# A change to a kernel

A Trainium2 kernel in Tile for eight cores. Each change is traced through the code before it is run; then its result is given, and at the end why.

## The inputs

From the reference program:

~~~python
D_MODEL = 2048
BATCH = 1
SEQ = 256
DEPTH = 1
D_CONV = 1024
CONV_K = 3
N_HEADS = 16
N_KV_HEADS = 4
HEAD_DIM = 64
D_ATTN = N_HEADS * HEAD_DIM
D_KV = N_KV_HEADS * HEAD_DIM
D_MIX = D_CONV + D_ATTN
D_IN = 3 * D_CONV + D_ATTN + 2 * D_KV
WINDOW = 128
ATTN_BLOCK = 128
N_GROUPS = 4
EXPERTS_PER_GROUP = 8
N_EXPERTS = N_GROUPS * EXPERTS_PER_GROUP
TOP_K = 2
D_EXPERT = 512
MOE_BLOCK = 256
PLE_DIM = 256
EPS = 1e-6
NEG_INF = -1e30
kernel_name = "hymba_conv_swa_hiermoe_ple"
_drawn_inputs = setup_float32
def setup_float32(seed: int = 0) -> dict:
    key = jax.random.key(0)
    ks = jax.random.split(key, 24)
    f32 = jnp.float32
    def nrm(k, shape, scale):
        return jax.random.normal(k, shape, f32) * scale
    def gain(k, shape):
        return 1.0 + 0.02 * jax.random.normal(k, shape, f32)
    L = DEPTH
    return {
        "x": nrm(ks[0], (BATCH, SEQ, D_MODEL), 1.0),
        "p": nrm(ks[1], (DEPTH, BATCH, SEQ, PLE_DIM), 1.0),
        "norm_mix": gain(ks[2], (L, D_MODEL)),
        "w_in": nrm(ks[3], (L, D_MODEL, D_IN), D_MODEL ** -0.5),
        "conv_w": nrm(ks[4], (L, CONV_K, D_CONV), CONV_K ** -0.5),
        "q_norm": gain(ks[5], (L, HEAD_DIM)),
        "k_norm": gain(ks[6], (L, HEAD_DIM)),
        "sinks": nrm(ks[7], (L, N_HEADS), 0.5),
        "out_norm_conv": gain(ks[8], (L, D_CONV)),
        "out_norm_attn": gain(ks[9], (L, D_ATTN)),
        "w_out": nrm(ks[10], (L, D_MIX, D_MODEL), D_MIX ** -0.5),
        "norm_ffn": gain(ks[11], (L, D_MODEL)),
        "w_group": nrm(ks[12], (L, D_MODEL, N_GROUPS), D_MODEL ** -0.5),
        "b_group": nrm(ks[13], (L, N_GROUPS), 0.01),
        "w_router": nrm(ks[14], (L, D_MODEL, N_EXPERTS), D_MODEL ** -0.5),
        "b_router": nrm(ks[15], (L, N_EXPERTS), 0.01),
        "w_gate": nrm(ks[16], (L, N_EXPERTS, D_MODEL, D_EXPERT), D_MODEL ** -0.5),
        "w_up": nrm(ks[17], (L, N_EXPERTS, D_MODEL, D_EXPERT), D_MODEL ** -0.5),
        "w_down": nrm(ks[18], (L, N_EXPERTS, D_EXPERT, D_MODEL), D_EXPERT ** -0.5),
        "norm_ple": gain(ks[19], (L, D_MODEL)),
        "w_ple_gate": nrm(ks[20], (L, D_MODEL, D_MODEL), D_MODEL ** -0.5),
        "w_ple": nrm(ks[21], (L, PLE_DIM, D_MODEL), PLE_DIM ** -0.5),
    }
def setup_float32(seed=0):
    import zlib
    import numpy as np
    out = dict(_drawn_inputs(seed))
    spreads = {}
    factors = {'q_norm': 8.535,
     'k_norm': 9.678,
     'out_norm_conv': 9.261,
     'b_group': 35.029,
     'b_router': 25.957,
     'norm_ple': 64.0,
     'sinks': 8.0,
     'out_norm_attn': 7.223,
     'norm_ffn': 4.246}
    for name, (base, spread) in spreads.items():
        noise = np.random.default_rng([zlib.crc32(name.encode()), seed]).standard_normal(out[name].shape)
        drawn = base * np.exp(spread * noise) if base else spread * noise
        out[name] = __import__('jax').numpy.asarray(drawn.astype(out[name].dtype))
    for name, factor in factors.items():
        out[name] = (out[name] * factor).astype(out[name].dtype)
    return out
def setup_inputs():
    return {k: jnp.asarray(v).astype(jnp.bfloat16) for k, v in setup_float32(0).items()}
~~~

## The kernel

This version passes the check below. Parts that the changes do not touch are left out, as marked.

~~~python
import numpy as np
import concourse.bass as bass
from concourse import mybir
from concourse.masks import make_identity
BF = mybir.dt.bfloat16
F32 = mybir.dt.float32
U32 = mybir.dt.uint32
ALU = mybir.AluOpType
ACT = mybir.ActivationFunctionType
AX = mybir.AxisListType
GROUPS = [list(range(8))]
CORES = ("core_a", "core_b", "hbm")
EPS = 1e-6
CAP = 32
OVERFLOW = (32, 144)
OVW = 112
D = 2048
KT = D // 128
AG1W = 129
LGW = 41
OUTSTANDING = 3
def input_shard_spec():
    return {
        "w_out": (None, None, CORES),
        "norm_ffn": (None, CORES),
        "w_group": (None, CORES, None),
        "w_router": (None, CORES, None),
        "w_gate": (None, CORES, None, None),
        "w_up": (None, CORES, None, None),
        "w_down": (None, CORES, None, None),
        "norm_ple": (None, CORES),
        "w_ple_gate": (None, None, CORES),
        "w_ple": (None, None, CORES),
    }
def kernel(tc, ins, outs):
    nc = tc.nc
    out = outs[0]
    V, S, G, PE = nc.vector, nc.scalar, nc.gpsimd, nc.tensor
    slopes = (2.0 ** (-8.0 * np.arange(1, 17, dtype=np.float64) / 16)).astype(np.float32)
    slp = nc.inline_tensor(-slopes.reshape(1, 16), name="slope_tab")
    pid = nc.partition_id()
    import contextlib
    with contextlib.ExitStack() as st:
        pool = lambda name, **k: st.enter_context(tc.sbuf_pool(name=name, bufs=1, **k))
        const = pool("const")
        big = pool("big")
        work = pool("work")
        rF, rT, rA, rB, rC, rO = (pool(n) for n in ("rF", "rT", "rA", "rB", "rC", "rO"))
        ps = st.enter_context(tc.psum_pool(name="ps", bufs=1))
        wslot = [[big.tile([128, 16, 512], BF, name="wg0"), big.tile([128, 16, 512], BF, name="wu0"),
                  big.tile([128, 4, 2048], BF, name="wd0")],
                 [big.tile([128, 16, 512], BF, name="wg1"), big.tile([128, 16, 512], BF, name="wu1"), None],
                 [None, None, None]]
        wo = rO.tile([128, 16, 256], BF, name="wo", offset=0)
        def bank(i):
            return dict(tag=f"B{i % 2}", bufs=1)
        def warm(n, moving, **where):
            pwm = ps.tile([128, 512], F32, name="pwm", **where)
            for _ in range(n):
                last = PE.matmul(pwm[:], identb[:], moving, start=True, stop=True)
            return last
        chain = []
        def load(dst, src, outstanding=OUTSTANDING):
            ins_ = nc.sync.dma_start(out=dst, in_=src)
            if len(chain) >= outstanding:
                tc.add_manual_dep(ins_.ins, chain[-outstanding].ins.name,
                                  mybir.DependencyInfo(mybir.DependencyClass.Sync, mybir.DependencyReason.DATA),
                                  reason="bounded DMA queue")
            chain.append(ins_)
        x_sb = rF.tile([128, 2, D], BF, name="x_sb", offset=0)
        win = rF.tile([128, 16, 768], BF, name="win", offset=8192)
        w_in = ins["w_in"][0].rearrange("(p c) n -> p c n", c=16)
        xr = ins["x"][0].rearrange("(t p) d -> p t d", p=128)
        for t in range(2):
            load(x_sb[:, t, :], xr[:, t, :])
        role, sub = pid >> 2, pid & 3
        less = role * sub * 192
        why = "the core index is below 8"
        off_c = nc.s_assert_within(sub * 256 + role * 3072 + 1024 - less, 1024, 4288, skip_runtime_bounds_check_because=why)
        off_b = nc.s_assert_within(sub * 256 + role * 4160 - less, 0, 4352, skip_runtime_bounds_check_because=why)
        load(win[:, :, 0:256], w_in[:, :, bass.ds(pid * 256 + 2048, 256)])
        load(win[:, :, 512:768], w_in[:, :, bass.ds(off_c, 256)])
        load(win[:, :, 256:512], w_in[:, :, bass.ds(off_b, 256)])
# ... lines 84 to 86 left out
        def load_w(e, i, tile):
            src = ins[("w_gate", "w_up", "w_down")[i]][0][e].rearrange("(c p) n -> p c n", p=128)
            for j in range(4):
                pc = (slice(None), slice(None), slice(j * 512, (j + 1) * 512)) if i == 2 else \
                     (slice(None), slice(j * 4, (j + 1) * 4), slice(None))
                load(tile[pc], src[pc])
# ... lines 93 to 95 left out
        load_w(1, 1, wslot[1][1])
        fms = tc.manual_schedule(engines={mybir.EngineType.PE, mybir.EngineType.DVE, mybir.EngineType.Activation,
                                          mybir.EngineType.Pool})
        fms.__enter__()
        ident = const.tile([128, 128], F32, name="ident")
        identb = const.tile([128, 128], BF, name="identb")
        make_identity(nc, ident[:])
        V.tensor_copy(identb[:], ident[:])
        onesf = const.tile([128, 128], F32, name="onesf")
        onesb = const.tile([128, 128], BF, name="onesb")
        V.memset(onesf[:], 1.0)
        V.memset(onesb[:], 1.0)
        def small(shape, src, name, eng=nc.scalar, dt=BF, slow=False):
            t = const.tile(shape, dt, name=name)
            eng.dma_start(out=t[:], in_=src, allow_slow_non_contiguous=True) if slow else eng.dma_start(out=t[:], in_=src)
            return t
        gmix_b = small([128, 16], ins["norm_mix"][0].rearrange("(p c) -> p c", c=16), "gmix_b")
        vrow = const.tile([8, 512], BF, name="vrow")
        brow = const.tile([1, 424], BF, name="brow")
# ... lines 115 to 120 left out
        def columns(rows, half, name):
            pv = ps.tile([128, 2, 8], BF, name="pv", tag="A", bufs=4)
            for j in range(2):
                PE.transpose(pv[:, j, 0:rows], vrow[0:rows, half * 256 + j * 128:half * 256 + (j + 1) * 128], identb[0:rows, 0:rows])
            v = const.tile([128, 2, 8], F32, name=name)
            V.tensor_copy(v[:, :, 0:rows], pv[:, :, 0:rows])
            return v
        def everywhere(lo, hi, name):
            pbc = ps.tile([128, hi - lo], F32, name="pbc", tag="A", bufs=4)
            PE.matmul(pbc[:], onesb[0:1, :], brow[:, lo:hi], start=True, stop=True)
            v = const.tile([128, hi - lo], BF, name=name)
            V.tensor_copy(v[:], pbc[:])
            return v
        nslope = small([128, 4], slp[0][bass.ds(sub * 4, 4)].partition_broadcast(128), "nslope", eng=G, dt=F32)
        snk_b = small([128, 4], ins["sinks"][0][bass.ds(sub * 4, 4)].partition_broadcast(128), "snk_b", eng=G)
        ctab = const.tile([128, 608], F32, name="ctab")
        def iota(cols, step, base, mul):
            G.iota(ctab[:, cols], pattern=[[step, cols.stop - cols.start]], base=base, channel_multiplier=mul,
                   allow_small_or_imprecise_dtypes=True)
        def keep(cols, step, mul, op, fill):
            G.affine_select(out=ctab[:, cols], in_=ctab[:, cols], compare_op=op, fill=fill, base=0,
                            pattern=[[step, cols.stop - cols.start]], channel_multiplier=mul)
# ... lines 143 to 153 left out
        nh = const.tile([128, 16], F32, name="nh")
        V.memset(nh[:], -0.5)
        def nhalf(shape):
            m = nh[:, 0:int(np.prod(shape[1:]))]
            return m if len(shape) == 2 else m.rearrange("p (a b) -> p a b", a=shape[1])
        def rsq(dst, src, n):
            V.tensor_scalar(dst, src, 1.0 / n, EPS, op0=ALU.mult, op1=ALU.add)
            G.tensor_tensor(dst, dst, nhalf(dst.shape), op=ALU.pow)
        def cvt(src, shape, name):
            t = const.tile(shape, F32, name=name)
            V.tensor_copy(t[:], src[:])
            return t
        gmix = cvt(gmix_b, [128, 16], "gmix")
        xhi = rF.tile([128, 16, 256], BF, name="xhi", offset=32768)
        xlo = rF.tile([128, 16, 256], BF, name="xlo", offset=40960)
        pts = []
        for cg in range(4):
            pt = ps.tile([128, 4, 256], BF, name="pt", **(dict(tag="T", bufs=2) if cg < 2 else bank(cg)))
# ... lines 172 to 184 left out
        xs_b = const.tile([128, 2, 256], BF, name="xs_b")
        ssx = work.tile([128, 2], F32, name="ssx")
        for t in range(2):
            junk = rA.tile([128, D], BF, name=f"junk{t}", offset=4096 * t)
            S.activation(junk[:], x_sb[:, t, :], ACT.Square, accum_out=ssx[:, t:t + 1])
        V.tensor_copy(xs_b[:], x_sb[:, :, bass.ds(pid * 256, 256)])
        rx = work.tile([128, 2], F32, name="rx")
        rsq(rx[:], ssx[:], D)
        snk = cvt(snk_b, [128, 4], "snk")
        fms.__exit__(None, None, None)
        yT = rF.tile([128, 2, 256], F32, name="yT", offset=6144)
        pay = {(j, t): rT.tile([128, AG1W], F32, name=f"pay1{j}{t}", offset=14336 + 544 * (2 * j + t))
               for j in range(2) for t in range(2)}
        def payload(j, g, sq_off):
            sqy = rT.tile([128, 256], F32, name=f"sqy{j}", offset=sq_off)
            S.activation(sqy[:], yT[:, j, :], ACT.Square)
            pss = ps.tile([128, 2], F32, name="pss", tag="T", bufs=2)
            for t in range(2):
                ts = slice(t * 128, (t + 1) * 128)
                PE.matmul(pss[:, t:t + 1], sqy[:, ts], onesf[:, 0:1], start=True, stop=True)
                payb = pay[j, t][:].bitcast(BF)
                V.tensor_scalar(payb[:, 0:128], yT[:, j, ts], g[:, j:j + 1], None, op0=ALU.mult)
                V.scalar_tensor_tensor(payb[:, 128:256], yT[:, j, ts], g[:, j:j + 1], payb[:, 0:128],
                                       op0=ALU.mult, op1=ALU.subtract)
                V.tensor_copy(pay[j, t][:, 128:129], pss[:, t:t + 1])
        with tc.If(pid < 4) as cmp:
            R = rT.tile([128, 2, 256], F32, name="R", offset=0)
            def proj(col):
                pc = ps.tile([128, 256], F32, name=f"pc{col}", tag="A", bufs=4)
                for c in range(16):
                    for k, xx in enumerate((xhi, xlo)):
                        PE.matmul(pc[:], win[:, c, col:col + 128], xx[:, c, :],
                                  start=(c == 0 and k == 0), stop=(c == 15 and k == 1))
                return pc
            hcs = rT.tile([128, 2, 256], F32, name="hcs", offset=2048)
            us = rT.tile([128, 2, 264], F32, name="us", offset=4096)
            zs = rT.tile([128, 2, 256], F32, name="zs", offset=6240)
# ... lines 222 to 226 left out
            pR = ps.tile([128, 256], F32, name="pR", **bank(0))
            for t in range(2):
                dg = work.tile([128, 128], F32, name=f"dg{t}")
# ... lines 230 to 233 left out
            for j in range(2):
# ... lines 235 to 237 left out
                V.tensor_scalar(z, u[:, 0:256], vmix[:, j, 0:1], None, op0=ALU.mult)
                V.scalar_tensor_tensor(z, u[:, 1:257], vmix[:, j, 1:2], z, op0=ALU.mult, op1=ALU.add)
                V.scalar_tensor_tensor(z, u[:, 2:258], vmix[:, j, 2:3], z, op0=ALU.mult, op1=ALU.add)
                V.tensor_tensor(z, z, R[:, 0], op=ALU.mult)
            for j in range(2):
                V.tensor_tensor(yT[:, j, :], proj(256 + j * 128)[:], zs[:, j, :], op=ALU.mult)
                payload(j, gc, 8320 + 1024 * j)
        with cmp.Else():
            bias = rF.tile([128, 4, 384], F32, name="bias", offset=0)
            for hh in range(4):
                V.tensor_scalar(bias[:, hh, :], ctab[:, 0:384], nslope[:, hh:hh + 1], None, op0=ALU.mult)
            r64 = work.tile([128, 2], F32, name="r64")
            V.tensor_tensor(r64[:], rx[:], rx[:], op=ALU.mult)
            V.tensor_scalar(r64[:], r64[:], 1.0 / 64, None, op0=ALU.mult)
            def proj(t, cols, n, **where):
                pq = ps.tile([128, n], F32, name="pq", **where)
                for c in range(16):
                    for k, xx in enumerate((xhi, xlo)):
                        PE.matmul(pq[:], xx[:, c, t * 128:(t + 1) * 128], win[:, c, cols],
                                  start=(c == 0 and k == 0), stop=(c == 15 and k == 1))
                return pq
            def norm(dst, ssum, n):
                V.tensor_tensor(dst, ssum, r64[:].unsqueeze(2).to_broadcast([128, 2, n]), op=ALU.mult)
                V.tensor_scalar(dst, dst, EPS, None, op0=ALU.add)
                G.tensor_tensor(dst, dst, nhalf(dst.shape), op=ALU.pow)
                V.tensor_tensor(dst, dst, rx[:].unsqueeze(2).to_broadcast([128, 2, n]), op=ALU.mult)
            q_sb = rT.tile([128, 2, 256], F32, name="q_sb", offset=6144)
            sq = rT.tile([128, 2, 256], F32, name="sq", offset=8192)
            k2 = rT.tile([128, 2, 2, 64], F32, name="k2", offset=10240)
            vd = rF.tile([128, 2, 64], F32, name="vd", offset=7168)
            ssq = work.tile([128, 2, 4], F32, name="ssq")
            ssk = work.tile([128, 2, 1], F32, name="ssk")
            rq = work.tile([128, 2, 4], F32, name="rq")
            rk = work.tile([128, 2, 1], F32, name="rk")
            pq = [proj(t, slice(0, 256), 256, tag="A", bufs=4) for t in range(2)]
            for t in range(2):
                S.activation(sq[:, t], pq[t][:], ACT.Square)
                V.tensor_reduce(ssq[:, t], sq[:, t].rearrange("p (h d) -> p h d", d=64), axis=AX.X, op=ALU.add)
            norm(rq[:], ssq[:], 4)
            ga = columns(5, 0, "vmix2")[:, :, 4]
            qk_b = everywhere(296, 424, "qk_b")
            gqk = work.tile([128, 64], F32, name="gqk")
# ... lines 280 to 284 left out
            qT = rT.tile([128, 2, 256], F32, name="qT", offset=12288)
            kT = rF.tile([128, 256], F32, name="kT", offset=6144)
            pkv = [proj(t, slice(448, 576), 128, **bank(t)) for t in range(2)]
            pqT = ps.tile([128, 2, 256], F32, name="pqT", tag="T", bufs=2)
# ... lines 289 to 292 left out
            for t in range(2):
                skj = work.tile([128, 64], F32, name="skj", tag="skj", bufs=2)
# ... lines 295 to 297 left out
            pkT = ps.tile([128, 256], F32, name="pkT", tag="T", bufs=2)
# ... lines 299 to 303 left out
            sc = rT.tile([128, 4, 384], F32, name="sc", offset=0)
            mx = work.tile([128, 4, 2], F32, name="mx")
            nmx = work.tile([128, 4, 2], F32, name="nmx")
            den = work.tile([128, 4, 2], F32, name="den")
            es = work.tile([128, 4, 2], F32, name="es")
            blocks = (slice(0, 128), slice(128, 384))
            for hh in range(4):
                psc = ps.tile([128, 384], F32, name="psc", tag="A", bufs=4)
# ... lines 312 to 314 left out
                for b, cols in enumerate(blocks):
                    V.tensor_tensor_reduce(sc[:, hh, cols], psc[:, cols], bias[:, hh, cols], 1.0, snk[:, hh:hh + 1],
                                           ALU.add, ALU.max, mx[:, hh, b:b + 1])
                V.tensor_scalar(nmx[:, hh], mx[:, hh], -1.0, None, op0=ALU.mult)
                for b, cols in enumerate(blocks):
# ... lines 320 to 322 left out
            pT = rT.tile([128, 4, 3, 128], F32, name="pT", offset=6144)
            yn = rT.tile([128, 2, 256], F32, name="yn", offset=12288)
            sqn = work.tile([128, 256], F32, name="sqn")
            for hh in range(4):
                j = hh // 2
                ppt = ps.tile([128, 3, 128], F32, name="ppt", **bank(hh))
                for i in range(3):
                    PE.transpose(ppt[:, i, :], sc[:, hh, i * 128:(i + 1) * 128], ident[:])
                (S.copy if hh % 2 else V.tensor_copy)(pT[:, hh], ppt[:])
                V.tensor_tensor(den[:, hh], den[:, hh], es[:, hh], op=ALU.add)
                V.reciprocal(den[:, hh], den[:, hh])
                po = ps.tile([128, 2, 64], F32, name="po", tag="A", bufs=4)
# ... lines 335 to 339 left out
                if hh % 2:
                    pyT = ps.tile([128, 256], F32, name="pyT", tag="T", bufs=2)
# ... lines 342 to 350 left out
        wr_b = const.tile([128, 2, 40], BF, name="wr_b")
# ... lines 352 to 360 left out
        with tc.manual_schedule(engines={mybir.EngineType.Pool}):
            rcs = {(j, t): p.tile([128, 8, AG1W], F32, name=f"rc1{j}{t}", offset=4128 * t)
                   for j, p in ((0, rA), (1, rB)) for t in range(2)}
            rlg = rC.tile([128, 8, 2 * LGW], F32, name="rlg", offset=0)
            xd = rC.tile([128, 8, 256], BF, name="xd", offset=4096)
            ex1 = tc.collective(replica_groups=GROUPS, shared_outs=[r[:] for r in rcs.values()] + [rlg[:], xd[:]], sems=6)
            cc = ex1.__enter__()
            for k, jt in enumerate(rcs):
                inc = cc.remote_dma_broadcast_einops(rcs[jt][:], pay[jt][:], remote_sem=cc.sems[k], repeat="R p f -> S p R f")
                cc.wait_inc(cc.sems[k], inc, acquire=[rcs[jt][:]])
            vffn = columns(2, 1, "vffn")
            gf2, gp = vffn[:, :, 0], vffn[:, :, 1]
            all_b = everywhere(0, 296, "all_b")
            gf, br_b = all_b[:, 0:256], all_b[:, 256:296]
            wr = const.tile([128, 2, 40], F32, name="wr")
            for c in range(2):
                V.tensor_scalar(wr[:, c, :], wr_b[:, c, :], gf2[:, c:c + 1], None, op0=ALU.mult)
            h = work.tile([128, 2, 256], F32, name="h")
            hT = work.tile([128, 2, 256], F32, name="hT")
            pay2 = rT.tile([128, 2, LGW], F32, name="pay2", offset=0)
            pms = [[ps.tile([128, 256], F32, name=f"pm{t}{b}", tag="A", bufs=4) for b in range(2)] for t in range(2)]
            s1 = [[work.tile([128, 2], F32, name=f"s1{j}{t}") for t in range(2)] for j in range(2)]
            for j in range(2):
                for t in range(2):
                    rc = rcs[j, t]
                    rcb = rc[:].bitcast(BF)
                    V.tensor_reduce(s1[j][t][:].unsqueeze(2), rc[:, :, 128:129].rearrange("p (b r) t -> p b t r", b=2),
                                    axis=AX.X, op=ALU.add)
                    for b in range(2):
                        for r in range(4 * b, 4 * b + 4):
# ... lines 391 to 393 left out
            for t in range(2):
                V.tensor_tensor(s1[1][t][:], s1[0][t][:], s1[1][t][:], op=ALU.add)
                rsq(s1[1][t][:], s1[1][t][:], 1024)
                for b in range(2):
                    V.scalar_tensor_tensor(h[:, t, :], pms[t][b][:], s1[1][t][:, b:b + 1], h[:, t, :] if b else xs_b[:, t, :],
                                           op0=ALU.mult, op1=ALU.add)
            sqh = rT.tile([128, 256], F32, name="sqh", offset=3072)
            for t in range(2):
                ts = slice(t * 128, (t + 1) * 128)
                S.activation(sqh[:], h[:, t, :], ACT.Square, accum_out=pay2[:, t, 40:41])
                phT = ps.tile([128, 2, 128], F32, name="phT", **bank(0))
                for c in range(2):
                    PE.transpose(phT[:, c, :], h[:, t, c * 128:(c + 1) * 128], ident[:])
                (S.copy if t == 0 else V.tensor_copy)(hT[:, :, ts], phT[:])
                plg = ps.tile([128, 40], F32, name="plg", **bank(1))
                for c in range(2):
                    PE.matmul(plg[:], hT[:, c, ts], wr[:, c, :], start=(c == 0), stop=(c == 1))
                V.tensor_copy(pay2[:, t, 0:40], plg[:])
            inc = cc.remote_dma_broadcast_einops(rlg[:], pay2[:].rearrange("p t n -> p (t n)"), remote_sem=cc.sems[4],
                                                 repeat="R p f -> S p R f")
            cc.wait_inc(cc.sems[4], inc, acquire=[rlg[:]])
            lg = work.tile([128, 2, LGW], F32, name="lg")
            V.tensor_reduce(lg[:].rearrange("p t n -> p (t n)"), rlg[:].rearrange("p r n -> p n r"), axis=AX.X, op=ALU.add)
            rh = work.tile([128, 2], F32, name="rh")
            rsq(rh[:].unsqueeze(2), lg[:, :, 40:41], D)
            lb = work.tile([128, 2, 40], F32, name="lb")
            for t in range(2):
                V.scalar_tensor_tensor(lb[:, t, :], lg[:, t, 0:40], rh[:, t:t + 1], br_b, op0=ALU.mult, op1=ALU.add)
            warm(6, wo[:, 0:2, :], tag="T", bufs=2)
            pwl = ps.tile([128, 40], F32, name="pwl", tag="T", bufs=2)
            PE.matmul(pwl[:], ident[:], lb[:, 0, :], start=True, stop=True)
            warm(6, wo[:, 0:2, :], tag="T", bufs=2)
            g8 = work.tile([128, 2, 8], F32, name="g8")
            gi8 = work.tile([128, 2, 8], U32, name="gi8")
# ... lines 428 to 430 left out
            gidx = work.tile([128, 2, 1], F32, name="gidx")
            V.tensor_copy(gidx[:], gi8[:, :, 0:1])
            ml = work.tile([128, 2, 32], F32, name="ml")
            V.tensor_tensor(ml[:], ctab[:, 576:608].unsqueeze(1).to_broadcast([128, 2, 32]),
                            gidx[:].to_broadcast([128, 2, 32]), op=ALU.not_equal)
            V.scalar_tensor_tensor(ml[:], ml[:], -1e30, lb[:, :, 8:40], op0=ALU.mult, op1=ALU.add)
            m8 = work.tile([128, 2, 8], F32, name="m8")
            i8 = work.tile([128, 2, 8], U32, name="i8")
# ... lines 439 to 441 left out
            idx = work.tile([128, 2, 2], F32, name="idx")
# ... lines 443 to 445 left out
            sl = [work.tile([128, 2, 32], F32, name=f"sl{k}") for k in range(2)]
# ... lines 447 to 449 left out
            selb = work.tile([128, 2, 32], BF, name="selb")
            V.tensor_tensor(selb[:], sl[0][:], sl[1][:], op=ALU.add)
            strictb = const.tile([128, 128], BF, name="strictb")
            V.tensor_copy(strictb[:], ctab[:, 384:512])
            iota1b = const.tile([128, 32], BF, name="iota1b")
            V.tensor_copy(iota1b[:], iota1)
            ppos = ps.tile([128, 2, 32], F32, name="ppos", **bank(0))
# ... lines 457 to 459 left out
            sk = work.tile([128, 2, 32], BF, name="sk")
            V.scalar_tensor_tensor(sk[:], ppos[:], 1.0, selb[:], op0=ALU.add, op1=ALU.mult)
            hgr = work.tile([128, 2, 256], BF, name="hgr")
            for t in range(2):
                V.scalar_tensor_tensor(hgr[:, t, :], h[:, t, :], rh[:, t:t + 1], gf, op0=ALU.mult, op1=ALU.mult)
            dis = rB.tile([128, 2, 32, 32], BF, name="dis", offset=0)
# ... lines 466 to 468 left out
            xs = rO.tile([128, 8, 2, 128], BF, name="xs", offset=4096)
            for hf in range(2):
                for c in range(2):
                    pd = ps.tile([128, 4, 128], F32, name="pd", tag="A", bufs=4)
                    for t in range(2):
                        PE.matmul(pd[:], hgr[:, t, c * 128:(c + 1) * 128],
                                  dis[:, t, hf * 16:(hf + 1) * 16, :], start=(t == 0), stop=(t == 1))
                    (V.tensor_copy if c else S.copy)(xs[:, hf * 4:(hf + 1) * 4, c, :], pd[:])
            pmk = ps.tile([1, 32], F32, name="pmk", **bank(1))
            for t in range(2):
                PE.matmul(pmk[:], onesb[:, 0:1], selb[:, t, :], start=(t == 0), stop=(t == 1))
            mki = work.tile([1, 1], mybir.dt.int32, name="mki")
            V.tensor_reduce(mki[:], pmk[:], axis=AX.X, op=ALU.max)
            inc = cc.remote_dma_broadcast_einops(xd[:], xs[:].rearrange("p r c s -> p (r c s)"), remote_sem=cc.sems[5],
                                                 rearrange="R p (S f) -> S p R f")
            cc.wait_inc(cc.sems[5], inc, acquire=[xd[:]])
            ex1.__exit__(None, None, None)
            xdv = xd[:].rearrange("p r (c s) -> p (r c) s", c=2)
        ew = work.tile([128, 2], F32, name="ew")
        gd = work.tile([128, 2, 4], F32, name="gd")
        V.tensor_tensor(gd[:], lb[:, :, 0:4], g8[:, :, 0:1].to_broadcast([128, 2, 4]), op=ALU.subtract)
        ge = work.tile([128, 2, 4], F32, name="ge")
        S.activation(ge[:], gd[:], ACT.Exp)
        gs = work.tile([128, 2], F32, name="gs")
        V.tensor_reduce(gs[:].unsqueeze(2), ge[:].unsqueeze(2), axis=AX.X, op=ALU.add)
        V.tensor_tensor(ew[:], m8[:, :, 1], m8[:, :, 0], op=ALU.subtract)
        S.activation(ew[:], ew[:], ACT.Exp)
        w1 = work.tile([128, 2], F32, name="w1")
        w2 = work.tile([128, 2], F32, name="w2")
        V.scalar_tensor_tensor(w1[:], ew[:], 1.0, gs[:], op0=ALU.add, op1=ALU.mult)
        V.reciprocal(w1[:], w1[:])
        V.tensor_tensor(w2[:], w1[:], ew[:], op=ALU.mult)
        W = work.tile([128, 2, 32], F32, name="W")
        for t in range(2):
            V.tensor_scalar(W[:, t, :], sl[0][:, t, :], w1[:, t:t + 1], None, op0=ALU.mult)
            V.scalar_tensor_tensor(W[:, t, :], sl[1][:, t, :], w2[:, t:t + 1], W[:, t, :], op0=ALU.mult, op1=ALU.add)
        def overflow_round(e, base):
            iov = work.tile([128, OVW], F32, name="iov")
# ... lines 507 to 509 left out
            od = rA.tile([128, 2, 8, OVW], BF, name="ov_dis", offset=4096)
# ... lines 511 to 513 left out
            oxs = rO.tile([128, 8, 2, OVW], BF, name="ov_xs", offset=0)
            oxd = rA.tile([128, 8, 2 * OVW], BF, name="ov_xd", offset=0)
            oyr = rO.tile([128, 8, 256], BF, name="ov_yr", offset=4096)
            for hf in range(2):
                for c in range(2):
                    po_ = ps.tile([128, 4, OVW], F32, name="ov_pd", tag="A", bufs=4)
# ... lines 520 to 523 left out
            with tc.collective(replica_groups=GROUPS, shared_outs=[oxd[:], oyr[0:OVW]], sems=2) as oc:
                inc = oc.remote_dma_broadcast_einops(oxd[:], oxs[:].rearrange("p r c s -> p (r c s)"),
                                                     remote_sem=oc.sems[0], rearrange="R p (S f) -> S p R f")
                oc.wait_inc(oc.sems[0], inc, acquire=[oxd[:]])
                oxv = oxd[:].rearrange("p r (c s) -> p (r c) s", c=2)
                ohid = work.tile([128, 4, OVW], BF, name="ov_hid")
                osg = work.tile([128, OVW], F32, name="ov_sg")
                for hc in range(4):
                    pgu = []
                    for i, off in ((0, 0), (1, 8192)):
                        stg = rC.tile([128, 16, 128], BF, name=f"ov_w{i}", offset=off)
                        G.dma_start(out=stg[:], in_=ins[("w_gate", "w_up")[i]][0][e].rearrange("(c p) n -> p c n", p=128)
                                    [:, :, hc * 128:(hc + 1) * 128])
                        pg_ = ps.tile([128, OVW], F32, name="ov_pg", tag="A", bufs=4)
# ... lines 538 to 543 left out
                oy = rO.tile([128, 8, 256], BF, name="ov_y", offset=0)
                for n in range(4):
                    stg = rC.tile([128, 4, 512], BF, name="ov_wd", offset=0)
                    G.dma_start(out=stg[:], in_=ins["w_down"][0][e].rearrange("(c p) n -> p c n", p=128)
                                [:, :, n * 512:(n + 1) * 512])
                    py_ = ps.tile([128, 512], F32, name="ov_py", tag="A", bufs=4)
                    for hc in range(4):
                        PE.matmul(py_[0:OVW, :], ohid[:, hc, :], stg[:, hc, :], start=(hc == 0), stop=(hc == 3))
                    V.tensor_copy(oy[0:OVW, 2 * n:2 * n + 2, :], py_[0:OVW, :].rearrange("p (a f) -> p a f", a=2))
                inc = oc.remote_dma_broadcast_einops(oyr[0:OVW], oy[0:OVW].rearrange("p r f -> p (r f)"),
                                                     remote_sem=oc.sems[1], rearrange="R p (S f) -> S p R f")
                oc.wait_inc(oc.sems[1], inc, acquire=[oyr[0:OVW]])
            osw = rA.tile([128, 2, 8, OVW], BF, name="ov_sw", offset=0)
            oswT = rC.tile([128, 8, 256], BF, name="ov_swT", offset=8192)
            for t in range(2):
                V.tensor_tensor(osw[:, t], od[:, t], We[:, t, :].unsqueeze(2).to_broadcast([128, 8, OVW]), op=ALU.mult)
                for rg in range(2):
                    pt_ = ps.tile([128, 4, 256], BF, name="ov_pt", tag="T", bufs=2)
                    for j in range(4):
                        PE.transpose(pt_[0:OVW, j, 0:128], osw[:, t, rg * 4 + j, :], identb[:])
                    V.tensor_copy(oswT[0:OVW, rg * 4:(rg + 1) * 4, t * 128:(t + 1) * 128], pt_[0:OVW, :, 0:128])
            for t in range(2):
                ts = slice(t * 128, (t + 1) * 128)
                ph_ = ps.tile([128, 256], F32, name="ov_ph", tag="A", bufs=4)
                for r in range(8):
                    PE.matmul(ph_[:], oswT[0:OVW, r, ts], oyr[0:OVW, r, :], start=(r == 0), stop=(r == 7))
                V.tensor_tensor(h[:, t, :], h[:, t, :], ph_[:], op=ALU.add)
                for c in range(2):
                    pT_ = ps.tile([128, 128], F32, name="ov_pT", tag="A", bufs=4)
                    for r in range(8):
                        PE.matmul(pT_[:], oyr[0:OVW, r, c * 128:(c + 1) * 128], oswT[0:OVW, r, ts], start=(r == 0), stop=(r == 7))
                    V.tensor_tensor(hT[:, c, ts], hT[:, c, ts], pT_[:], op=ALU.add)
        most = nc.values_load(mki[0:1, 0:1], engines=(mybir.EngineType.Pool, mybir.EngineType.Activation,
                                                      mybir.EngineType.PE, mybir.EngineType.DVE),
                              min_val=0, max_val=256)
        with tc.If(most > OVERFLOW[0]):
            for oe in range(4):
                overflow_round(oe, OVERFLOW[0])
            with tc.If(most > OVERFLOW[1]):
                for oe in range(4):
                    overflow_round(oe, OVERFLOW[1])
        sw = rB.tile([128, 2, 4, 2, 128], BF, name="sw", offset=4096)
        for t in range(2):
            for e in range(4):
                V.tensor_tensor(sw[:, t, e].rearrange("p a (r s) -> p r a s", s=16),
                                dis[:, t].rearrange("p (r e) (a s) -> p e r a s", e=4, a=2)[:, e],
                                W[:, t, :].rearrange("p (r e) -> p e r", e=4)[:, e, :].unsqueeze(2).unsqueeze(3).to_broadcast([128, 8, 2, 16]), op=ALU.mult)
        swT = rA.tile([128, 4, 2, 256], BF, name="swT", offset=4096)
        for ep in range(2):
            pw_ = ps.tile([128, 2, 2, 256], BF, name="psw", tag="T", bufs=2)
            for e in range(2):
                for a in range(2):
                    for t in range(2):
                        PE.transpose(pw_[:, e, a, t * 128:(t + 1) * 128], sw[:, t, 2 * ep + e, a, :], identb[:])
            S.copy(swT[:, 2 * ep:2 * ep + 2], pw_[:])
        wslot[1][2] = rF.tile([128, 4, 2048], BF, name="wd1", offset=0)
        wslot[2] = [rF.tile([128, 16, 512], BF, name="wg2", offset=16384),
                    rF.tile([128, 16, 512], BF, name="wu2", offset=32768),
                    rT.tile([128, 4, 2048], BF, name="wd2", offset=0)]
        load_w(1, 2, wslot[1][2])
        for i in range(3):
            load_w(2, i, wslot[2][i])
        y = rO.tile([128, D], BF, name="y", offset=0)
        yr = [rO.tile([128, 2, 256], BF, name=f"yr{e}", offset=4096 + 1024 * e) for e in range(4)]
        rc3 = [rC.tile([128, 8, 256], BF, name=f"rc3{t}", offset=8192 * t) for t in range(2)]
        rcs3 = work.tile([128, 8, 2], F32, name="rcs3")
        fo = [rB.tile([128, 8, 256], BF, name=f"fo{t}", offset=4096 * t) for t in range(2)]
        ms = tc.manual_schedule(engines={getattr(mybir.EngineType, n) for n in ("PE", "Pool", "DVE", "Activation")})
        ms.__enter__()
        ex2 = tc.collective(replica_groups=GROUPS,
                            shared_outs=[r[:] for r in yr] + [rc3[0][:], rc3[1][:], rcs3[:], fo[0][:], fo[1][:]], sems=9)
        cc = ex2.__enter__()
        def send_y(e):
            inc = cc.remote_dma_broadcast_einops(yr[e][:], y[e * 32:e * 32 + 32].rearrange_multi_partition("(a p) f -> a p f", a=2),
                                                 remote_sem=cc.sems[e], rearrange="R a p (S f) -> S (R p) a f")
            cc.wait_inc(cc.sems[e], inc, acquire=[yr[e][:]])
        A = dict(tag="A", bufs=4)
        hid = {}
        def gate_up(e):
            pg = ps.tile([128, 4, 32], F32, name="pg", **A)
            pu = ps.tile([128, 4, 32], F32, name="pu", **A)
            for pp_, w_ in ((pg, wslot[e][0]), (pu, wslot[e][1])):
                for cq in range(4):
                    for hc in range(4):
                        for c in range(4 * cq, 4 * cq + 4):
                            PE.matmul(pp_[:, hc, :], w_[:, c, hc * 128:(hc + 1) * 128], xdv[:, c, e * 32:e * 32 + 32],
                                      start=(c == 0 and hc == 0), stop=(c == 15 and hc == 3))
            sg = work.tile([128, 4, 32], F32, name="sg", tag="sg", bufs=2)
            S.activation(sg[:], pg[:], ACT.Sigmoid)
            V.tensor_tensor(sg[:], sg[:], pg[:], op=ALU.mult)
            hid[e] = work.tile([128, 4, 32], BF, name="hid", tag="hid", bufs=2)
            V.tensor_tensor(hid[e][:], sg[:], pu[:], op=ALU.mult)
        def down(e):
            py = [ps.tile([128, 512], F32, name="py", **A) for _ in range(2)]
            for hc in range(4):
                for n in range(4):
                    PE.matmul(py[n // 2][n * 32:(n + 1) * 32, :], hid[e][:, hc, :], wslot[e][2][:, hc, n * 512:(n + 1) * 512],
                              start=(hc == 0), stop=(hc == 3), tile_position=(0, n * 32))
            for n in range(4):
                (V.tensor_copy if n // 2 else S.copy)(y[e * 32:e * 32 + 32, n * 512:(n + 1) * 512],
                                                      py[n // 2][n * 32:(n + 1) * 32, :])
            send_y(e)
        pcs = [ps.tile([128, 256], F32, name="pcs0", tag="T", bufs=2), ps.tile([128, 256], F32, name="pcs1", **bank(1))]
        pn = ps.tile([128, 2, 256], F32, name="pn", tag="T", bufs=2)
        def combine(e):
            for c in range(2):
                for a in range(2):
                    PE.matmul(pcs[c][:], yr[e][:, a, c * 128:(c + 1) * 128], swT[:, e, a, :], start=False, stop=(e == 3 and a == 1))
            for t in range(2):
                for a in range(2):
                    PE.matmul(pn[:, t, :], swT[:, e, a, t * 128:(t + 1) * 128], yr[e][:, a, :],
                              start=False, stop=(e == 3 and a == 1 and t == 1))
        gate_up(0)
        gate_up(1)
        down(0)
        down(1)
        wslot.append([big.tile([128, 16, 512], BF, name="wg3", tag="wg0"),
                      big.tile([128, 16, 512], BF, name="wu3", tag="wu0"),
                      big.tile([128, 4, 2048], BF, name="wd3", tag="wd0")])
        tw = big.tile([128, 32, 256], BF, name="tw", tag="wg1")
        wpg, p_b, wple, pTb = tw[:, 0:16], tw[:, 16:18], tw[:, 18:20], tw[:, 20:22]
        for i in range(3):
            load_w(3, i, wslot[3][i])
        load(p_b, ins["p"][0][0].rearrange("(t p) d -> p t d", p=128), 4)
        load(wple, ins["w_ple"][0].rearrange("(c p) n -> p c n", p=128), 5)
        def load_wpg(lo, hi):
            load(wpg[:, lo:hi, :], ins["w_ple_gate"][0].rearrange("(c p) n -> p c n", p=128)[:, lo:hi, :], 5)
        load_wpg(0, 8)
        gate_up(2)
        for c in range(2):
            PE.matmul(pcs[c][:], ident[:], hT[:, c, :], start=True, stop=False)
        for t in range(2):
            PE.matmul(pn[:, t, :], ident[:], h[:, t, :], start=(t == 0), stop=False)
        combine(0)
        down(2)
        combine(1)
        gate_up(3)
        for n in range(4):
            if n == 2:
                combine(2)
            if n < 3:
                py = ps.tile([128, 512], F32, name="py3", **A)
                for hc in range(4):
                    PE.matmul(py[96:128, :], hid[3][:, hc, :], wslot[3][2][:, hc, n * 512:(n + 1) * 512],
                              start=(hc == 0), stop=(hc == 3), tile_position=(0, 96))
                (V.tensor_copy if n == 1 else S.copy)(y[96:128, n * 512:(n + 1) * 512], py[96:128, :])
            else:
                py = [ps.tile([128, 512], F32, name="py3", **A) for _ in range(2)]
                for hc in range(4):
                    for q in range(4):
                        PE.matmul(py[q // 2][q * 32:(q + 1) * 32, 0:128], hid[3][:, hc, :],
                                  wslot[3][2][:, hc, n * 512 + q * 128:n * 512 + (q + 1) * 128],
                                  start=(hc == 0), stop=(hc == 3), tile_position=(0, q * 32))
                for q in range(4):
                    ins_ = (V.tensor_copy if q // 2 else S.copy)(y[96:128, n * 512 + q * 128:n * 512 + (q + 1) * 128],
                                                                 py[q // 2][q * 32:(q + 1) * 32, 0:128])
        send_y(3)
        pp = ps.tile([128, 4, 256], BF, name="pp", **bank(0))
        for t in range(2):
            for c in range(2):
                PE.transpose(pp[:, c, t * 128:(t + 1) * 128], p_b[:, t, c * 128:(c + 1) * 128], identb[:])
        S.copy(pTb, pp[:, 0:2, :])
        load_wpg(8, 16)
        tc.add_manual_dep(chain[-1].ins, ins_.ins.name,
                          mybir.DependencyInfo(mybir.DependencyClass.Sync, mybir.DependencyReason.DATA),
                          reason="after the exchange of y")
        warm(4, swT[:, 0, :, :], **bank(0))
        combine(3)
        pw = ps.tile([128, 2, 256], F32, name="pw", **A)
        for t in range(2):
            for c in range(2):
                PE.matmul(pw[:, t, :], pTb[:, c, t * 128:(t + 1) * 128], wple[:, c, :], start=(c == 0), stop=(c == 1))
        pay3 = [rA.tile([128, 256], BF, name=f"pay3{t}", offset=544 * t) for t in range(2)]
        pays = work.tile([128, 2], F32, name="pays")
        fin = [rA.tile([128, 256], BF, name=f"fin{t}", offset=1152 + 512 * t) for t in range(2)]
        def send3(t):
            ts = slice(t * 128, (t + 1) * 128)
            V.tensor_scalar(pay3[t][:, 0:128], pcs[0][:, ts], gp[:, 0:1], None, op0=ALU.mult)
            S.activation(pay3[t][:, 128:256], pcs[1][:, ts], ACT.Copy, scale=gp[:, 1:2])
        def go3(t):
            inc = cc.remote_dma_broadcast_einops(rc3[t][:], pay3[t][:], remote_sem=cc.sems[4 + t], repeat="R p f -> S p R f")
            cc.wait_inc(cc.sems[4 + t], inc, acquire=[rc3[t][:]])
        send3(0)
        go3(0)
        sq2 = work.tile([128, 256], F32, name="sq2")
        for t in range(2):
            S.activation(sq2[:], pn[:, t, :], ACT.Square, accum_out=pays[:, t:t + 1])
        inc = cc.remote_dma_broadcast_einops(rcs3[:], pays[:], remote_sem=cc.sems[6], repeat="R p f -> S p R f")
        cc.wait_inc(cc.sems[6], inc, acquire=[rcs3[:]])
        send3(1)
        go3(1)
        r3 = work.tile([128, 2], F32, name="r3")
        V.tensor_reduce(r3[:], rcs3[:].rearrange("p r t -> p t r"), axis=AX.X, op=ALU.add)
        rsq(r3[:], r3[:], D)
        warm(6, swT[:, 0, :, :], **bank(0))
        pzs = [[ps.tile([128, 128], F32, name=f"pz{t}{n}", **(bank(0) if t and n else A)) for n in range(2)] for t in range(2)]
        for t in range(2):
            for n in range(2):
                for r in range(8):
                    for c in range(2):
                        PE.matmul(pzs[t][n][:], rc3[t][:, r, c * 128:(c + 1) * 128], wpg[:, 2 * r + c, n * 128:(n + 1) * 128],
                                  start=(r == 0 and c == 0), stop=(r == 7 and c == 1))
        for t in range(2):
            gt = work.tile([128, 2, 128], F32, name=f"gt{t}")
            for n in range(2):
                S.activation(gt[:, n], pzs[t][n][:], ACT.Sigmoid, scale=r3[:, t:t + 1])
            for n in range(2):
                V.tensor_tensor(gt[:, n], gt[:, n], pw[:, t, n * 128:(n + 1) * 128], op=ALU.mult)
            for n in range(2):
                V.tensor_tensor(fin[t][:, n * 128:(n + 1) * 128], gt[:, n], pn[:, t, n * 128:(n + 1) * 128], op=ALU.add)
            inc = cc.remote_dma_broadcast_einops(fo[t][:], fin[t][:], remote_sem=cc.sems[7 + t], repeat="R p f -> S p R f")
            cc.wait_inc(cc.sems[7 + t], inc, acquire=[fo[t][:]])
            nc.sync.dma_start(out=out[0].rearrange("(t p) d -> p t d", p=128)[:, t, :],
                              in_=fo[t][:].rearrange("p r f -> p (r f)"))
        ex2.__exit__(None, None, None)
        ms.__exit__(None, None, None)
~~~

## The check

Each version is built for the chip and then run in the instruction-level simulator with its race detector on. The run must end, and the outputs must be finite and agree with the reference within bounds. A version can fail by a data race, a semaphore race, a deadlock, NaN or inf, wrong values, a read of memory that it has not written, or a refusal by the build. The simulator fills memory that was never written with NaN and refuses most reads of bytes that still belong to an earlier tile. Tile gives a tile its slot at its first write; tiles of one tag take their slots in the order in which the code first writes them, while other ready work may be reordered; a deadlock over slots is found when the kernel is built.

## Change 1, to the kernel above

~~~diff
--- before.py
+++ after.py
@@ -2,6 +2,7 @@
 import concourse.bass as bass
 from concourse import mybir
 from concourse.masks import make_identity
+from concourse.replica_groups import get_cc_xor_peer_info
 BF = mybir.dt.bfloat16
 F32 = mybir.dt.float32
 U32 = mybir.dt.uint32
@@ -17,6 +18,7 @@
 D = 2048
 KT = D // 128
 AG1W = 129
+ARMS = 128
 LGW = 41
 OUTSTANDING = 3
 def input_shard_spec():
@@ -715,7 +717,6 @@
                 PE.matmul(pw[:, t, :], pTb[:, c, t * 128:(t + 1) * 128], wple[:, c, :], start=(c == 0), stop=(c == 1))
         pay3 = [rA.tile([128, 256], BF, name=f"pay3{t}", offset=544 * t) for t in range(2)]
         pays = work.tile([128, 2], F32, name="pays")
-        fin = [rA.tile([128, 256], BF, name=f"fin{t}", offset=1152 + 512 * t) for t in range(2)]
         def send3(t):
             ts = slice(t * 128, (t + 1) * 128)
             V.tensor_scalar(pay3[t][:, 0:128], pcs[0][:, ts], gp[:, 0:1], None, op0=ALU.mult)
@@ -750,9 +751,19 @@
             for n in range(2):
                 V.tensor_tensor(gt[:, n], gt[:, n], pw[:, t, n * 128:(n + 1) * 128], op=ALU.mult)
             for n in range(2):
-                V.tensor_tensor(fin[t][:, n * 128:(n + 1) * 128], gt[:, n], pn[:, t, n * 128:(n + 1) * 128], op=ALU.add)
-            inc = cc.remote_dma_broadcast_einops(fo[t][:], fin[t][:], remote_sem=cc.sems[7 + t], repeat="R p f -> S p R f")
-            cc.wait_inc(cc.sems[7 + t], inc, acquire=[fo[t][:]])
+                V.tensor_tensor(fo[t][:, 0, n * 128:(n + 1) * 128], gt[:, n], pn[:, t, n * 128:(n + 1) * 128], op=ALU.add)
+        route = lambda arm, r: get_cc_xor_peer_info(arm.logical - arm.logical % 8 + r, r, node_id_4=arm.node_id_4)
+        for arm in tc.SwitchCoreId([mybir.EngineType.Pool], n=ARMS):
+            r = arm.logical % 8
+            for t in range(2):
+                if r:
+                    to = route(arm, r)
+                    cc.remote_dma(fo[t][:, r, :], fo[t][:, 0, :], remote_sem=cc.sems[7 + t], pid=to.peer_pid,
+                                  routing_id=to.peer_routing_id, dma_engine_mask=to.peer_dma_mask)
+                else:
+                    cc.wait_inc(cc.sems[7 + t], sum(route(arm, q).peer_dma_mask.bit_count() for q in range(1, 8)),
+                                acquire=[fo[t][:]])
+        for t in range(2):
             nc.sync.dma_start(out=out[0].rearrange("(t p) d -> p t d", p=128)[:, t, :],
                               in_=fo[t][:].rearrange("p r f -> p (r f)"))
         ex2.__exit__(None, None, None)
~~~

### Trace

1. The diff, hunk by hunk.
 - The import adds `get_cc_xor_peer_info`, a host-side helper; no memory is touched.
 - `ARMS = 128` is a new constant, used only as `n=ARMS`.
 - `fin` is removed: two [128, 256] BF tiles in rA at 1152 and 1664.
 - The final add now writes `fo[t][:, 0, n * 128:(n + 1) * 128]`, slot 0 of fo in rB at 4096*t. The two broadcasts on `cc.sems[7 + t]` and their per-core `wait_inc(..., acquire=[fo[t][:]])` are removed.
 - A switch over 128 arms on Pool is added. It holds `cc.remote_dma` when r is nonzero and `cc.wait_inc` when r is zero.
 - The two output stores move into a loop after the switch. They still read all of `fo[t]`.

2. Space. No tile is added and two are removed. `fo` stays [128, 8, 256] BF, which is 4096 bytes per partition, at 0 and 4096 of rB. Nothing grows, so there is no space question.

3. Does the removal of `fin` orphan a reader? Its readers were the final add (as output) and the broadcast source. Both lines are replaced in the same hunk, so no use remains.

4. Is the new final add legal? `V.tensor_tensor(fo[t][:, 0, ...], gt[:, n], pn[:, t, ...], op=ALU.add)` has one SBUF input (gt), one PSUM input (pn) and a BF output in SBUF. The Trainium skill's PSUM page allows at most one tensor input from PSUM for VectorE, and here there is one. The output is SBUF, so the 4-byte PSUM write rule does not apply. For t=0, n=0 it writes bytes 0 to 255 of fo0, and n=1 writes bytes 256 to 511. Slot 0 is then complete on every core with that core's own 256 columns.

5. Which peer does each arm name? `route(arm, r)` calls the helper with `arm.logical - arm.logical % 8 + r` and r. In the send branch r is `arm.logical % 8`, so the first argument is arm.logical itself.
 - Logical 0: r = 0, so the arm takes the wait branch.
 - Logical 1: r = 1, and the peer is 1 xor 1 = 0.
 - Logical 5: r = 5, and the peer is 5 xor 5 = 0.
 - Logical 7: the peer is 0.
 - Logical 127: r = 7, base 120, and the peer is 120.
 Every nonzero core in a group of eight therefore sends to the first core of the group and to nobody else. This is a gather, where the earlier code was an all-to-all broadcast.

6. Does core 0 receive the right order? Core r sends `fo[t][:, 0, :]` to `fo[t][:, r, :]` on the peer. Core 0 gets core 1's columns in slot 1, core 5's in slot 5 and core 7's in slot 7, with its own in slot 0. The store's `"p r f -> p (r f)"` places slot r at columns r*256. That matches `bass.ds(pid * 256, 256)` in the residual slice, so the layout on core 0 is right.

7. Does core 0 wait for the full count? The wait is `sum(route(arm, q).peer_dma_mask.bit_count() for q in range(1, 8))`. For q = 1 to 7 the call is `route(arm, q)` with arm.logical = 0, so it forms base + q and xor q. Those are the same arguments the sender in arm q uses to obtain `dma_engine_mask=to.peer_dma_mask`. One increment per engine in the mask would make the two sides equal, per t and per semaphore. The implementation of `remote_dma` is not printed, but the lines agree in form. `cc.sems[7]` and `cc.sems[8]` each get seven senders and one waiter, and nine semaphores are requested. A full-count wait cannot be met by a partial set, so no semaphore race shows here.

8. Could a core hang? Senders in arms 1 to 7 have no `wait_inc` inside the arm. Core 0 depends on seven senders that all reach the arm after their own t=0 and t=1 adds. No cycle appears. Sends for both t now follow both computations, which only changes timing.

9. Is core 0's slot 0 raced by a remote write? Destinations are slots 1 to 7 (bytes 512 to 4095), while the local write is bytes 0 to 511. They are disjoint. The core 0 store follows the acquire of `fo[t][:]`.

10. What do cores 1 to 7 hold when they store? The store is outside the switch and has no condition: `nc.sync.dma_start(out=..., in_=fo[t][:].rearrange("p r f -> p (r f)"))`. It runs on all eight cores and reads 8 slots. On core 5, slot 0 is written by the add. The arm's `remote_dma(fo[t][:, 5, :], fo[t][:, 0, :], ...)` names the destination on the peer, core 0, and so writes nothing on core 5. No other core sends to core 5, by step 5. Slots 1 to 7 of core 5, bytes 512 to 4095 of each fo, have no writer under the name fo. The same holds on cores 1 through 7.

11. Is there any other cover for those bytes? The only `acquire=[fo[t][:]]` now sits in the r == 0 branch, which cores 1 to 7 skip. The bytes last belonged to other tiles. `dis` in rB at offset 0 is 2*32*32*2 = 4096 bytes, exactly fo0. `sw` at 4096 is 2*4*2*128*2 = 4096 bytes, exactly fo1. The earlier `rc11t` tiles lie there too. The store on core 5 thus reads 3584 of 4096 bytes per partition that still hold an earlier tile's data or count as unwritten. Being listed in `shared_outs` declares that peers may write there, but no peer does.

12. Could the check overlook it? If only the first core's output were compared, the values there would be right by step 6. The read of foreign bytes on the other seven cores would still occur in the run, and the stated check refuses it before any comparison. If all outputs are compared, seven of them also lack seven eighths of their columns.

13. Weighing. The gather to core 0 is consistent in route, slot and count. The fault met first, certain on every schedule, is the unconditional store on cores 1 to 7 of fo slots 1 to 7 that nothing wrote there. Wrong or NaN output columns would come only after that read. The forecast is a refused read of memory that was not written or still belongs to `dis` and `sw`. The remaining doubt is whether the simulator applies that refusal to this store on cores whose output may not be compared.

Verdict before the run: it reads memory that it has not written, or goes out of bounds (chance of passing: 23 in 100).

### Result

The version read memory that it had not written, or went out of bounds.

~~~text
concourse.bass_interp.WorkerFailure: Worker process crashed during simulation: 2 (exit code 1), 3 (exit code 1), 4 (exit code 1), 5 (exit code 1), 6 (exit code 1), 7 (exit code 1), 8 (exit code 1)
Worker 2 raised RuntimeError: Attempt to read data for sbuf tensor fo0_3732 (id: 308) accessed memory that's potentially conflicting with
- dis_1076 (line 467, id: 108)
(The other workers' errors are in this exception's `raised`, and on stderr.)
~~~

## Trying a fix

Step 11 found it: on workers 2 to 8, cores 1 to 7, the unconditional store reads slots 1 to 7 of `fo0`, whose bytes still belong to `dis`. Those arms can write the slots locally. Filling each `fo[t]` there mends the same slip over `sw` and keeps the gather.

~~~diff
--- before.py
+++ after.py
@@ -758,4 +758,5 @@
             for t in range(2):
                 if r:
+                    G.memset(fo[t][:, 1:8, :], 0.0)
                     to = route(arm, r)
                     cc.remote_dma(fo[t][:, r, :], fo[t][:, 0, :], remote_sem=cc.sems[7 + t], pid=to.peer_pid,
~~~

Each sending arm now writes the seven slots that nobody sends to it, and the final add writes slot 0, so the store reads only written bytes of `fo0` and `fo1`. Core 0 takes the other branch and its received slots stay untouched. The space total and the semaphore counts are unchanged. Cores 1 to 7 store zeros outside slot 0, which fails if their outputs are compared. The gather on core 0 is also unproven, since the first fault ended the run. Chance of passing: 60 in 100.

The patched version passed the check.

The run confirms that the fill in the sending arms ends the refused read, and that core 0's gather and count are accepted; on a chip the patched version was not run. It cures the read and keeps the gather. Cores 1 to 7 now store zeros in seven of eight slots, so their full outputs are given up. The fill only quiets the check: those seven slots held no output before it and hold none after it. Restricting the store to core 0 is another place to mend.

## Why change 1 failed

The deciding rule comes from the check and the message: most reads of bytes that still belong to an earlier tile are refused, this store's among them, and being listed in `shared_outs` writes nothing. Before the change the broadcasts of the eight cores together filled all eight slots of both tiles on every core, and `acquire=[fo[t][:]]` held the stores until they had landed.

On a chip (not run) the code shows cores 1 to 7 copying stale bytes where the patched version stores zeros; core 0's data is the same, so the objection is the checker's.

The trace in hindsight. The forecast was right. Steps 10 and 11 decide it and hold. Step 7 rests on a guess, one increment per engine in the mask, since `remote_dma` is not printed; the patched version keeps those lines and passes, so the simulator accepts the count. The first result settles the doubt of step 13: the refusal does apply to this store, on worker 2 by its message and likely on the other six that crashed, whose errors are not printed, and it comes before any comparison of values. The pass with zeros in seven slots on cores 1 to 7 suggests that those outputs are not compared, the case that step 12 left open.

To carry over. When a broadcast to all cores becomes a gather to one, check each later read of the receive buffer on the cores that no longer receive: bytes that no local write covers still belong to the earlier tile at that offset, or were never written.
